# Convolution-attention expert layers, then a recurrent, sparse-attention and MLP block

A Trainium2 kernel in Tile, and a series of changes to it. Each change is traced through the code, then its result is given.

Two layers of gated convolution, attention and routed experts run first, then a block with a recurrence, sparse attention and an MLP. Most projections go through `ws` or `as_`: `wload` brings a weight block into `raw` by a sync-queue DMA, the scalar engine copies it to `hi`, the vector engine writes the remainder `lo`, and three products (hi·hi, hi·lo, lo·hi) accumulate in PSUM. The depthwise convolution is a generator chained into `self.bg`; `behind` advances it one tap per step inside `wload` and the attention loop, and `norm_silu` runs at `i == 5` after `self.behind(4 * CK)` has drained it. Semaphores derived from the tile accesses in program order connect the engines, and pools with a fixed number of slots per tag bound the buffers.

## The inputs

The reference program's inputs, by name, type and shape:

~~~text
x: float32 [1, 256, 1024]
p: float32 [2, 1, 256, 256]
norm_mix: float32 [2, 1024]
w_in: float32 [2, 1024, 4608]
w_dw: float32 [2, 31, 512]
b_dw: float32 [2, 512]
ln_conv_g: float32 [2, 512]
ln_conv_b: float32 [2, 512]
w_attn_out: float32 [2, 512, 1024]
w_conv_out: float32 [2, 512, 1024]
b_conv_out: float32 [2, 1024]
w_out: float32 [2, 1024, 1024]
norm_ffn: float32 [2, 1024]
w_route_group: float32 [2, 1024, 4]
b_route_group: float32 [2, 4]
w_route_expert: float32 [2, 1024, 32]
b_route_expert: float32 [2, 32]
w_exp_gate: float32 [2, 32, 1024, 512]
w_exp_up: float32 [2, 32, 1024, 512]
w_exp_down: float32 [2, 32, 512, 1024]
norm_ple: float32 [2, 1024]
w_ple_proj: float32 [2, 256, 1024]
w_ple_gate: float32 [2, 1024, 1024]
norm_final: float32 [1024]
norm_mix_2: float32 [1, 1024]
w_in_2: float32 [1, 1024, 7344]
conv_w_2: float32 [1, 4, 1344]
conv_b_2: float32 [1, 1344]
gate_a_w_2: float32 [1, 4, 336, 336]
gate_a_b_2: float32 [1, 4, 336]
gate_x_w_2: float32 [1, 4, 336, 336]
gate_x_b_2: float32 [1, 4, 336]
lru_lambda_2: float32 [1, 1344]
phi_k_pe_2: float32 [1, 32, 64]
phi_k_w1_2: float32 [1, 2048, 256]
phi_k_w2_2: float32 [1, 256, 64]
phi_v_pe_2: float32 [1, 32, 64]
phi_v_w1_2: float32 [1, 2048, 256]
phi_v_w2_2: float32 [1, 256, 64]
q_norm_2: float32 [1, 64]
kc_norm_2: float32 [1, 64]
ks_norm_2: float32 [1, 64]
kw_norm_2: float32 [1, 64]
rel_bias_2: float32 [32, 16]
proj_a_2: float32 [1, 1344, 1024]
proj_b_2: float32 [1, 1024, 1024]
w_out_2: float32 [1, 1024, 1024]
norm_mlp_2: float32 [1, 1024]
w_mlp_in_2: float32 [1, 1024, 4096]
w_mlp_out_2: float32 [1, 4096, 1024]
~~~

## The kernel

This version passes the check below. Parts that the changes do not touch are left out, as marked.

~~~python
import itertools
import math
from contextlib import ExitStack
import numpy as np
import concourse.bass as bass
import concourse.tile as tile
from concourse import mybir
from concourse._compat import with_exitstack
F32 = mybir.dt.float32
F32R = mybir.dt.float32r
I32 = mybir.dt.int32
U32 = mybir.dt.uint32
AF = mybir.ActivationFunctionType
ALU = mybir.AluOpType
AX = mybir.AxisListType
PSUM = bass.MemoryType.PSUM
DRAM = bass.MemoryType.DRAM
P = 128
T = 256
D = 1024
KD = D // P
DEPTH = 2
EPS = 1e-6
NH = 8
HD = 64
CK = 31
NE = 32
EF = 512
CAP = 32
NQ = NE // 4
PLE = 256
RW = 112
RC = 12
D_RNN = 1344
NX = 11
NH2 = 16
NG = 4
NC_ = 15
BIG = 1e30
MR_BUFS = 15
WP, WQ = 4, 3
NACC = 4
RING0, RING1 = 15, 20
BG, BGH = 4, 5
KR = 2
NG1 = 2
NY = 1
RQ = lambda nc: nc.scalar
NL = 3
CHUNKS = (256, 256, 256, 128, 128)
NPRE = 4
AHEAD = (6, 8, 10, 12, 14, 16)
TCARGS = dict(schedule_with_timeline_sim=True)
C_ID, C_ONE, C_COS, C_SIN, C_MASK, C_TRI, C_J, C_IOTA = 0, 128, 256, 512, 768, 1152, 1280, 1408
C_COLS = 1408 + 64
FLEN = 512
def _consts():
# ... lines 58 to 60 left out
    inv = np.power(np.float32(10000.0), -np.arange(0, HD, 2, dtype=np.float32) / np.float32(HD)).astype(np.float32)
    ang = np.arange(T, dtype=np.float32)[None, :] * inv[:, None]
    c[:, C_COS:C_COS + T] = np.tile(np.cos(ang), (4, 1))
    c[:, C_SIN:C_SIN + T] = np.tile(np.sin(ang), (4, 1))
    def lnmult(q, k):
        d = q[:, None] - k[None, :]
        cnt = (d <= 128) * 1 + ((d % 4 == 0) & (d <= 512)) + ((d % 16 == 0) & (d <= 2048))
        cnt = np.where(d >= 0, cnt, 0)
        return np.where(cnt > 0, 8.0 * np.log(np.maximum(cnt, 1)), -8.0 * BIG)
# ... lines 70 to 76 left out
def _buckets():
    c = np.zeros((33, FLEN), np.float32)
    dist = 255 - np.arange(FLEN)
    dd = np.maximum(dist, 0)
    df = np.maximum(dd.astype(np.float32), np.float32(1.0))
    large = 16 + (np.log(df / np.float32(16)) / np.float32(math.log(8.0)) * np.float32(16)).astype(np.int32)
    large = np.minimum(large, 31)
    b = np.where(dd < 16, dd, large)
    b = np.where(dist < 0, 32, b)
    c[b, np.arange(FLEN)] = 1.0
    return c
VEC, RV, NV = {}, {}, {}
BIGW = ["x", "p", "w_in", "w_attn_out", "w_conv_out", "w_out", "w_route_group", "w_route_expert", "b_route_group",
# ... lines 90 to 92 left out
def host_arrays(inp):
# ... lines 94 to 96 left out
    def cols(reg, items, p):
        got, n = [], 0
        for key, v in items:
            m = np.ascontiguousarray(v).reshape(-1, p).T
            reg[key] = n
            n += m.shape[1]
            got.append(m)
        return np.ascontiguousarray(np.concatenate(got, 1))
    it = []
    for l in range(inp["norm_mix"].shape[0]):
        for nm in ("norm_mix", "norm_ffn", "norm_ple", "b_conv_out", "ln_conv_g", "ln_conv_b", "b_dw"):
            it.append(((nm, l), inp[nm][l]))
        it.append((("w_dw", l), np.ascontiguousarray(inp["w_dw"][l].reshape(CK, 4, P).transpose(1, 0, 2))))
    it.append((("norm_final", 0), inp["norm_final"]))
    it.append((("norm_mix_2", 0), inp["norm_mix_2"][0]))
    it.append((("norm_mlp_2", 0), inp["norm_mlp_2"][0]))
    out["vec"] = cols(VEC, it, P)
    out["rv"] = cols(RV, [(nm, inp[nm][0]) for nm in ("gate_a_b_2", "gate_x_b_2", "lru_lambda_2")], RW)
    it = [(nm, np.concatenate([inp[nm][0]] * 2)) for nm in ("q_norm_2", "ks_norm_2", "kw_norm_2", "kc_norm_2")]
# ... lines 116 to 119 left out
class Kern:
    def __init__(self, ctx, tc, a, out):
        self.tc, self.nc, self.a, self.out, self.ctx = tc, tc.nc, a, out, ctx
        self.uid = 0
        self.bg = iter(())
        ec = ctx.enter_context
        self.cp = ec(tc.tile_pool(name="cp", bufs=1))
        self.wp = ec(tc.tile_pool(name="wp", bufs=WP))
        self.wq = ec(tc.tile_pool(name="wq", bufs=WQ))
        self.sm = ec(tc.tile_pool(name="sm", bufs=2))
        self.acc = ec(tc.tile_pool(name="acc", bufs=NACC, space=PSUM))
        self.aux = ec(tc.tile_pool(name="aux", bufs=8 - NACC, space=PSUM))
        self.hp = ec(tc.tile_pool(name="hp", bufs=3))
        self.loads, self.gates = [], ()
        self.dr = ec(tc.tile_pool(name="dr", bufs=1, space=DRAM))
    def n(self, s="t"):
        self.uid += 1
        return f"{s}_{self.uid}"
    def ps(self, pool=None):
        return (pool or self.acc).tile([P, 512], F32, tag="ps", name=self.n("ps"))
    def h8(self, dt=F32):
        return self.hp.tile([P, 2 * D], dt, tag="h8", name=self.n("h8"))
    def new_hT(self, get=None):
        self.hT = [(get or self.h8)(F32R).rearrange("p (k t) -> p k t", k=KD) for _ in range(2)]
    def new_hn(self):
        self.hn = self.h8().rearrange("p (t d) -> p t d", t=2)
    def slot(self, dt=F32):
        return self.mr.tile([P, 2 * D], dt, tag="mw", name=self.n("mw"))
    def held(self, dt=F32):
        t = self.slot(dt)
        self.nc.gpsimd.memset(t[:, 0:1].bitcast(F32), 0.0)
        return t
    def mm(self, out, lhsT, rhs, start, stop):
        return self.nc.tensor.matmul(out, lhsT, rhs, start=start, stop=stop)
    def sub(self, lo, src, hi):
        self.nc.vector.tensor_tensor(lo, src, hi.bitcast(F32), op=ALU.subtract)
    def behind(self, n):
        for _ in range(n):
            next(self.bg, None)
    def split(self, hi, lo, src):
        self.nc.scalar.copy(hi, src)
        self.nc.vector.tensor_tensor(lo, src, hi.bitcast(F32), op=ALU.subtract)
    def wload(self, src, kp, nk, ncol, perm=None, p0=0):
        nc = self.nc
        raw = self.wp.tile([P, 1024], F32, tag="raw", name=self.n("raw"))
        ps = slice(p0, p0 + kp)
        v = raw[ps, :nk * ncol].rearrange("p (k n) -> p k n", k=nk)
        if isinstance(src, list):
            h = kp // len(src)
            for i, sr in enumerate(src):
                nc.sync.dma_start(v[i * h:(i + 1) * h], sr)
        elif isinstance(src, tuple):
            w = ncol // len(src)
            for i, sr in enumerate(src):
                nc.sync.dma_start(v[:, :, i * w:(i + 1) * w], sr)
        else:
            self.loads.append(nc.sync.dma_start(v, src))
            if len(self.loads) in self.gates:
                with self.tc.issue_after(self.loads[-1].ins):
                    self.ahead.append([self.epiece(*self.first_piece(len(self.ahead)), self.mr, "mw")])
        hi = self.wq.tile([P, 1024], F32R, tag="whi", name=self.n("whi"))
        lo = self.wq.tile([P, 1024], F32R, tag="wlo", name=self.n("wlo"))
        if perm is None:
            hv, lv = hi[ps, :nk * ncol], lo[ps, :nk * ncol]
            nc.scalar.copy(hv, raw[ps, :nk * ncol])
            self.sub(lv, raw[ps, :nk * ncol], hv)
        else:
            f = lambda t: t[:, :nk * ncol].rearrange("p (k s h j) -> p k s h j", k=nk, s=2, h=4)
            g = v.rearrange("p k (h s j) -> p k s h j", h=4, s=2)
            for s in range(2):
                nc.scalar.copy(f(hi)[:, :, s], g[:, :, s])
                self.sub(f(lo)[:, :, s], g[:, :, s], f(hi)[:, :, s])
        self.behind(BG)
        r = "p (k n) -> p k n"
        return (hi[ps, :nk * ncol].rearrange(r, k=nk), lo[ps, :nk * ncol].rearrange(r, k=nk))
    def wsrc(self, w, c0, ncol, kp, r0, nk):
        return w[r0:r0 + kp * nk, c0:c0 + ncol].rearrange("(k p) n -> p k n", p=kp)
    def ws(self, w, c0, ncol, M, act, sink, kp=P, nkp=4, perm=None, nk=None, src=None, tail=0):
        nk = nk or w.shape[0] // kp
        nc_ = ncol // M
        ps = self.ps()
        pv = ps[:M, :nc_ * T].rearrange("p (c t) -> p c t", c=nc_)
        parts = [(k0, min(nkp, nk - k0)) for k0 in range(0, nk, nkp)] + [(nk, 1)] * (tail > 0)
        for k0, n_k in parts:
            if k0 == nk:
                wv = self.wload(self.wsrc(w, c0, ncol, tail, nk * kp, 1), tail, 1, ncol, p0=P - tail)
            elif src is None:
                wv = self.wload(self.wsrc(w, c0, ncol, kp, k0 * kp, n_k), kp, n_k, ncol, perm)
            else:
                wv = self.wload(src(k0, n_k), kp, n_k, ncol, perm)
            last = k0 == parts[-1][0]
            for n, (i, j) in enumerate(((0, 0), (0, 1), (1, 0))):
                for c in range(nc_):
                    for k in range(n_k):
                        kk = k0 + k
                        self.mm(pv[:, c], wv[i][:, k, c * M:(c + 1) * M], act(j, kk), c == 0 and kk == 0 and n == 0,
                                last and c == nc_ - 1 and k == n_k - 1 and n == 2)
        sink(c0 // ncol, pv)
    def as_(self, w, c0, ncol, act, sink, nkp=2):
        nk = w.shape[0] // P
        pss = [self.ps() for _ in range(2)]
        for k0 in range(0, nk, nkp):
            wv = self.wload(self.wsrc(w, c0, ncol, P, k0 * P, nkp), P, nkp, ncol)
            for n, (j, i) in enumerate(((0, 0), (1, 0), (0, 1))):
                for tt in range(2):
                    for k in range(nkp):
                        kk = k0 + k
                        self.mm(pss[tt][:, :ncol], act(j, kk)[:, tt * P:(tt + 1) * P], wv[i][:, k, :],
                                kk == 0 and n == 0, kk == nk - 1 and n == 2)
        for tt in range(2):
            sink(tt, pss[tt][:, :ncol])
    def rstd(self, r, ss, inv_n, w):
        nc = self.nc
        ms = self.sm.tile([P, 32], F32, tag="ms", name=self.n("ms"))
        nc.vector.tensor_scalar(ms[:, :w], ss, inv_n, EPS, op0=ALU.mult, op1=ALU.add)
        nc.gpsimd.tensor_tensor(r, ms[:, :w], self.nhalf[:, :w], op=ALU.pow)
    def sq_part(self, i, src, c0, cw, tag="ss", vector=False):
        nc = self.nc
        if i == 0:
            self.ss = self.sm.tile([P, 4, 2], F32, tag=tag, name=self.n("ss"))
        for tt in range(2):
            junk = self.sm.tile([P, 512], F32, tag="junk", bufs=1, name=self.n("junk"))
            xs, acc = src[:, tt, c0:c0 + cw], self.ss[:, i, tt:tt + 1]
            if vector:
                nc.vector.tensor_tensor_reduce(out=junk[:, :cw], in0=xs, in1=xs, scale=1.0, scalar=0.0, op0=ALU.mult, op1=ALU.add, accum_out=acc)
            else:
                nc.scalar.activation(junk[:, :cw], xs, AF.Square, accum_out=acc)
    def ssq(self, n):
        nc = self.nc
        r = self.sm.tile([P, 2], F32, tag="r", name=self.n("r"))
        for i in range(1, n):
            nc.vector.tensor_tensor(self.ss[:, 0], self.ss[:, 0], self.ss[:, i], op=ALU.add)
        self.rstd(r, self.ss[:, 0], 1.0 / D, 2)
        return r
    def row(self, r):
        nc = self.nc
        dg = self.sm.tile([P, 512], F32, tag="junk", bufs=1, name=self.n("dg"))
        ps = self.ps(self.aux)
        for tt in range(2):
            nc.vector.tensor_scalar_mul(dg[:, tt * P:(tt + 1) * P], self.ident, r[:, tt:tt + 1])
            self.mm(ps[:, tt * P:(tt + 1) * P], self.ones, dg[:, tt * P:(tt + 1) * P], True, True)
        return ps
    def row_sb(self, r):
        rb = self.sm.tile([P, T], F32, tag="rB", bufs=1, name=self.n("rB"))
        self.nc.scalar.copy(rb, self.row(r)[:, :T])
        return rb
    def scale_hn(self, r):
        nc = self.nc
        nc.vector.tensor_scalar_mul(self.hn[:, 0, :], self.x[:, 0, :], r[:, 0:1])
        nc.scalar.activation(self.hn[:, 1, :], self.x[:, 1, :], AF.Copy, scale=r[:, 1:2])
    def turn(self, src, gcol, dst=None, kps=(0, 1, 2, 3), kds=None, plus=None):
        nc = self.nc
        for kds in [kds] if kds else [(2 * kp, 2 * kp + 1) for kp in kps]:
            ps = self.ps(self.aux)
            if plus is not None:
                parts = [(j, tt) for j in range(2) for tt in range(2)]
                for n in range(2):
                    for j, tt in parts:
                        w = plus[:, tt, j * P:(j + 1) * P] if n else src[:, tt, kds[j] * P:(kds[j] + 1) * P]
                        self.mm(ps[:, j * T + tt * P:j * T + (tt + 1) * P], w, self.ident, n == 0 and j + tt == 0, n == 1 and j + tt == 2)
            for j, kd in enumerate(kds if plus is None else ()):
                for tt in range(2):
                    self.turned = nc.tensor.transpose(ps[:, j * T + tt * P:j * T + (tt + 1) * P], src[:, tt, kd * P:(kd + 1) * P], self.ident)
            for j, kd in enumerate(kds):
                pj, g = ps[:, j * T:(j + 1) * T], self.vec[:, gcol + kd:gcol + kd + 1]
                if dst is not None:
                    if j == 0:
                        nc.vector.tensor_scalar_mul(dst[:, kd, :], pj, g)
                    else:
                        nc.scalar.activation(dst[:, kd, :], pj, AF.Copy, scale=g)
                else:
                    nc.scalar.activation(self.hT[0][:, kd, :], pj, AF.Copy, scale=g)
                    nc.vector.scalar_tensor_tensor(self.hT[1][:, kd, :], pj, g, self.hT[0][:, kd, :].bitcast(F32),
                                                   op0=ALU.mult, op1=ALU.subtract)
    def setup(self):
        nc, a, cp = self.nc, self.a, self.cp
        self.x = cp.tile([P, 2, D], F32, name="x")
# ... lines 297 to 299 left out
        cst = cp.tile([P, C_COLS], F32, name="cst")
        nc.scalar.dma_start(cst[:, :2 * P], a["consts"][:, :2 * P])
        self.vec = cp.tile([P, a["vec"].shape[1]], F32, name="vec")
# ... lines 303 to 314 left out
        self.nhalf = cp.tile([P, 32], F32, name="nhalf")
        nc.vector.memset(self.nhalf, -0.5)
        self.ones512 = cp.tile([P, P], F32, name="ones512")
        nc.vector.memset(self.ones512, 1.0 / 512.0)
        self.rv = cp.tile([RW, a["rv"].shape[1]], F32, name="rv")
        self.nv = cp.tile([P, a["nv"].shape[1]], F32, name="nv")
        self.spc = cp.tile([RW, 5, RC], F32, name="spc")
        g = VEC["norm_mix_2", 0]
        gf = VEC["norm_final", 0]
        nc.vector.tensor_tensor(self.vec[:, g:g + KD], self.vec[:, g:g + KD], self.vec[:, gf:gf + KD], op=ALU.mult)
        for l in range(DEPTH):
            w0 = VEC["w_dw", l]
            nc.vector.tensor_scalar_mul(self.vec[:, w0:w0 + 4 * CK], self.vec[:, w0:w0 + 4 * CK], 0.5)
            g0 = VEC["ln_conv_g", l]
            nc.vector.tensor_scalar_mul(self.vec[:, g0:g0 + 8], self.vec[:, g0:g0 + 8], 0.5)
    def layer(self, l):
        nc, tc, a = self.nc, self.tc, self.a
        vec = self.vec
        self.l = l
        w_in = a["w_in"][l]
# ... lines 335 to 342 left out
        rB2 = rB.unsqueeze(1).to_broadcast([P, 2, T])
        self.loads, self.ahead, self.gates = [], [], AHEAD
        with tc.tile_pool(name=f"d1_{l}", bufs=1) as dp:
            s8 = self.slot
            r4 = lambda t, o=0: t[:, o:o + 4 * T].rearrange("p (c t) -> p c t", c=4)
            r8 = lambda t: t[:, :8 * T].rearrange("p (c t) -> p c t", c=8)
            u = s8()[:, :4 * (T + CK - 1)].rearrange("p (c t) -> p c t", c=4)
            nc.gpsimd.memset(u[:, :, :CK - 1], 0.0)
            dB = s8()
            thc = r4(dB)
            quarter = lambda i: dB[:, i * 512:(i + 1) * 512].rearrange("p (c t) -> p c t", c=2)
            vcs = s8()
            cacc = r4(vcs)
            v = vcs[:, 4 * T:8 * T].rearrange("p (t n) -> p t n", t=2)
            w0, bd = VEC["w_dw", l], VEC["b_dw", l]
            def sink_cg(c, ps):
                c = 2 * (c - 8)
                th = thc[:, c:c + 2, :]
                nc.vector.tensor_tensor(th, ps, rB2, op=ALU.mult)
                nc.scalar.activation(th, th, AF.Tanh, scale=0.5)
                nc.vector.scalar_tensor_tensor(th, th, 1.0, rB2, op0=ALU.add, op1=ALU.mult)
            def sink_cu(c, ps):
                c = 2 * (c - 6)
                nc.vector.tensor_tensor(u[:, c:c + 2, CK - 1:], thc[:, c:c + 2, :], ps, op=ALU.mult)
            def conv(cs):
                for c in cs:
                    wc = w0 + c * CK
                    nc.vector.tensor_scalar(cacc[:, c, :], u[:, c, 0:T], vec[:, wc:wc + 1], vec[:, bd + c:bd + c + 1], op0=ALU.mult, op1=ALU.add)
                    yield
                    for j in range(1, CK):
                        nc.vector.scalar_tensor_tensor(cacc[:, c, :], u[:, c, j:j + T], vec[:, wc + j:wc + j + 1], cacc[:, c, :],
                                                       op0=ALU.mult, op1=ALU.add)
                        yield
            for i in range(2):
                self.ws(w_in, 2048 + 256 * i, 256, P, act, sink_cg)
                if l == 0 and i == 1:
                    with tc.issue_after(self.loads[5].ins):
                        nc.sync.dma_start(self.cst[:, 2 * P:], a["consts"][:, 2 * P:])
                        nc.sync.dma_start(self.rv, a["rv"])
                        nc.sync.dma_start(self.nv, a["nv"])
                self.ws(w_in, 1536 + 256 * i, 256, P, act, sink_cu)
                self.bg = itertools.chain(self.bg, conv((2 * i, 2 * i + 1)))
            def norm_silu():
                pm = self.ps(self.aux)
                for c in range(4):
                    self.mm(pm[:, :T], self.ones512, cacc[:, c, :], c == 0, c == 3)
                for c in range(4):
                    nc.vector.tensor_tensor(cacc[:, c, :], cacc[:, c, :], pm[:, :T], op=ALU.subtract)
                    nc.scalar.activation(thc[:, c, :], cacc[:, c, :], AF.Square)
                pcol = self.ps(self.aux)
                for tt in range(2):
                    for c in range(4):
                        self.mm(pcol[:, tt:tt + 1], thc[:, c, tt * P:(tt + 1) * P], self.ones[:, 0:1], c == 0, c == 3)
                rc = self.sm.tile([P, 2], F32, tag="rc", name=self.n("rc"))
                self.rstd(rc, pcol[:, 0:2], 1.0 / 512.0, 2)
                pv = self.row(rc)
                g0 = VEC["ln_conv_g", l]
                b0 = VEC["ln_conv_b", l]
                cv = [r4(cvs, i * 4 * T) for i in range(2)]
                for c in range(4):
                    nc.vector.tensor_tensor(cacc[:, c, :], cacc[:, c, :], pv[:, :T], op=ALU.mult)
                    nc.vector.tensor_scalar(cacc[:, c, :], cacc[:, c, :], vec[:, g0 + c:g0 + c + 1], vec[:, b0 + c:b0 + c + 1],
                                            op0=ALU.mult, op1=ALU.add)
                    nc.scalar.activation(thc[:, c, :], cacc[:, c, :], AF.Tanh)
                    nc.vector.scalar_tensor_tensor(cacc[:, c, :], thc[:, c, :], 1.0, cacc[:, c, :], op0=ALU.add, op1=ALU.mult)
                    self.split(cv[0][:, c, :], cv[1][:, c, :], cacc[:, c, :])
                return cv
            qk = {}
            rq = r8(s8())
            cosr = dp.tile([P, T], F32, name="cosr")
            sinr = dp.tile([P, T], F32, name="sinr")
            nc.vector.tensor_tensor(cosr, self.cos, rB, op=ALU.mult)
            nc.vector.tensor_tensor(sinr, self.sin, rB, op=ALU.mult)
            for grp in range(2):
                for nm, base in (("q", 0), ("k", 512)):
                    def sink_r(c, ps, key=(nm, grp)):
                        i = 2 * len(qk)
                        tc_, ts_ = quarter((2 + i) % 4), quarter((3 + i) % 4)
                        nc.vector.tensor_tensor(tc_, ps, cosr.unsqueeze(1).to_broadcast([P, 2, T]), op=ALU.mult)
                        nc.vector.tensor_tensor(ts_, ps, sinr.unsqueeze(1).to_broadcast([P, 2, T]), op=ALU.mult)
                        o1, o2 = rq[:, i], rq[:, i + 1]
                        nc.gpsimd.tensor_tensor(o1, tc_[:, 0], ts_[:, 1], op=ALU.subtract)
                        nc.gpsimd.tensor_tensor(o2, ts_[:, 0], tc_[:, 1], op=ALU.add)
                        qk[key] = (o1, o2)
                    self.ws(w_in, base + 256 * grp, 256, P, act, sink_r, perm=True)
            self.as_(w_in, 1024, 512, act, lambda tt, ps: nc.scalar.activation(v[:, tt, :], ps, AF.Copy, scale=r[:, tt:tt + 1]))
            oTs = s8(F32R)
            cvs = self.held(F32R)
# ... lines 431 to 435 left out
            nm_ = dp.tile([P, NH, 2], F32, name="nm")
            den = dp.tile([P, NH, 2], F32, name="den")
            rows = ((0, 0, P), (1, P, T))
            for hp in range(NH // 2):
                hs = (2 * hp, 2 * hp + 1)
                g = hp // 2
                q1, q2 = qk["q", g]
                k1, k2 = qk["k", g]
                pss = [self.ps(self.aux) for _ in hs]
                for tt, o, n in rows:
                    for i, (qq, kk) in enumerate(((q1, k1), (q2, k2))):
                        for j, h in enumerate(hs):
                            r = 32 * (h % 4)
                            self.mm(pss[j][:, o:o + n], qq[r:r + 32, tt * P:(tt + 1) * P], kk[r:r + 32, :n], i == 0, i == 1)
                ss = []
                for j, h in enumerate(hs):
                    s = part((2 * hp + j) % 4)
                    for tt, o, n in rows:
                        nc.vector.tensor_tensor_reduce(out=s[:, o:o + n], in0=pss[j][:, o:o + n], in1=self.mask[:, o:o + n], scale=-0.125,
                                                       scalar=3e38, op0=ALU.add, op1=ALU.min, accum_out=nm_[:, h, tt:tt + 1])
                    for tt, o, n in rows:
                        nc.scalar.activation(s[:, o:o + n], s[:, o:o + n], AF.Exp, bias=nm_[:, h, tt:tt + 1], scale=-1.0,
                                             accum_out=den[:, h, tt:tt + 1])
                    ss.append(s)
                d2_ = den[:, hs[0]:hs[0] + 2, :]
                nc.vector.reciprocal(d2_, d2_)
                pTs = []
                for j, h in enumerate(hs):
                    s = ss[j]
                    for tt, o, n in rows:
                        nc.scalar.activation(s[:, o:o + n], s[:, o:o + n], AF.Copy, scale=den[:, h, tt:tt + 1])
                    pt = self.ps(self.aux)
                    for b in range(3):
# ... lines 469 to 472 left out
                po = self.ps(self.aux)
                for j, h in enumerate(hs):
                    self.mm(po[64 * j:64 * j + 64, 0:T], v[:, 0, h * HD:(h + 1) * HD], pTs[j][:, 0:T], True, False)
                for j, h in enumerate(hs):
                    self.mm(po[64 * j:64 * j + 64, P:T], v[:, 1, h * HD:(h + 1) * HD], pTs[j][:, T:T + P], False, True)
                self.split(oT[0][:, hp, :], oT[1][:, hp, :], po[:, :T])
                self.behind(BGH)
            def sink_g(c, ps):
                c -= 10
                dst = tha if c < 4 else thb
                d = dst[:, 2 * (c % 4):2 * (c % 4) + 2, :]
                nc.vector.tensor_tensor(d, ps, rB2, op=ALU.mult)
                nc.scalar.activation(d, d, AF.Tanh, scale=0.5)
            for i in range(8):
                self.ws(w_in, 2560 + 256 * i, 256, P, act, sink_g)
                if i == 5:
                    self.behind(4 * CK)
                    cv = norm_silu()
            mg = self.hT
            def sink_a(c, ps):
                t = tha[:, 2 * c:2 * c + 2, :]
                nc.vector.scalar_tensor_tensor(t, t, 1.0, ps, op0=ALU.add, op1=ALU.mult)
            bo = VEC["b_conv_out", l]
            def sink_b(c, ps):
                wb = dA[:, c % 2 * 512:c % 2 * 512 + 512].rearrange("p (c t) -> p c t", c=2)
                for i in range(2):
                    nc.scalar.activation(wb[:, i], ps[:, i], AF.Identity, bias=vec[:, bo + 2 * c + i:bo + 2 * c + i + 1])
                tb, ta = thb[:, 2 * c:2 * c + 2, :], tha[:, 2 * c:2 * c + 2, :]
                nc.vector.scalar_tensor_tensor(tb, tb, 1.0, wb, op0=ALU.add, op1=ALU.mult)
                nc.vector.tensor_tensor(ta, ta, tb, op=ALU.add)
                self.split(mg[0][:, 2 * c:2 * c + 2, :], mg[1][:, 2 * c:2 * c + 2, :], ta)
            for i in range(4):
                self.ws(a["w_attn_out"][l], 256 * i, 256, P, lambda j, k: oT[j][:, k, :], sink_a)
            for i in range(4):
                self.ws(a["w_conv_out"][l], 256 * i, 256, P, lambda j, k: cv[j][:, k, :], sink_b)
            for i in range(4):
                cs = slice(i * 256, (i + 1) * 256)
                def sink_o(tt, ps, cs=cs):
                    xs = self.x[:, tt, cs]
                    nc.vector.scalar_tensor_tensor(xs, ps, 0.5, xs, op0=ALU.mult, op1=ALU.add)
                self.as_(a["w_out"][l], i * 256, 256, lambda j, k: mg[j][:, k, :], sink_o, 4)
# ... lines 514 to 517 left out
    def route(self, l, mp):
        nc, a = self.nc, self.a
        wr = mp.tile([P, KD, 36], F32, name="wr")
        nc.gpsimd.dma_start(wr[:, :, 32:36], a["w_route_group"][l].rearrange("(k p) n -> p k n", p=P))
        nc.gpsimd.dma_start(wr[:, :, 0:32], a["w_route_expert"][l].rearrange("(k p) n -> p k n", p=P))
        br = mp.tile([P, 36], F32, name="br")
# ... lines 524 to 526 left out
        lg = mp.tile([P, 2, 40], F32, name="lg")
        mg = mp.tile([P, 2, 8], F32, name="mg")
        mx = mp.tile([P, 2, 8], F32, name="mx")
        mi = mp.tile([P, 2, 8], U32, name="mi")
        mf = mp.tile([P, 2, 8], F32, name="mf")
        iot = self.iota
        A = mp.tile([P, 2, NE], F32, name="A")
        E2 = mp.tile([P, 2, NE, 2], F32, name="E2")
        gE, e2 = E2[:, :, :, 0], E2[:, :, :, 1]
        posm = mp.tile([P, 2, NE], F32, name="posm")
        posr = mp.tile([P, 2, NE], F32, name="posr")
        pen = mp.tile([P, 2, 4], F32, name="pen")
        sc = mp.tile([P, 2, 8], F32, name="sc")
# ... lines 540 to 542 left out
        def logits(ks):
            for k in ks:
                for tt in range(2):
                    self.mm(pls[tt][:, :36], self.xT[:, k, tt * P:(tt + 1) * P], wr[:, k, :], k == 0, k == KD - 1)
# ... lines 547 to 575 left out
        def gates():
# ... lines 577 to 588 left out
            cnt = mp.tile([P, NE], F32, name="cnt")
            nc.vector.tensor_copy(cnt, pc[:, :NE])
            nc.gpsimd.tensor_copy(posr, posm)
            rmax = mp.tile([P, 8], F32, name="rmax")
# ... lines 593 to 596 left out
            ri = mp.tile([P, 1], I32, name="ri")
            nc.vector.tensor_copy(ri, cm[:, 0:1])
            return ri
        return posm, posr, gE, gates
    def quad(self, l, q, posm, gE, extra=False, hook=None):
        hd = self.quad_in(l, q, posm, gE, extra, hook)
        for c0 in (0, 512):
            self.quad_out((hd,), c0, 512)
    def quad_in(self, l, q, posm, gE, extra=False, hook=None):
# ... lines 606 to 608 left out
        CW = 256 if extra else 512
# ... lines 610 to 643 left out
        G, U = self.ps(), self.ps()
        def gather(ks):
            ps = self.ps(self.aux)
            for j, k in enumerate(ks):
                for tt in range(2):
                    self.mm(ps[:, j * P:(j + 1) * P], self.hn[:, tt, k * P:(k + 1) * P], sel2[:, tt, :], tt == 0, tt == 1)
            k, n = ks[0], len(ks)
            nc.vector.tensor_tensor(xg[:, k:k + n, :], ps[:, :n * P].rearrange("p (k s) -> p k s", k=n),
                                    self.vec[:, gcol + k:gcol + k + n].unsqueeze(2).to_broadcast([P, n, P]), op=ALU.mult)
# ... lines 653 to 687 left out
    def first_piece(self, i):
        w = self.a[("w_exp_gate", "w_exp_up")[i % 2] if i < 2 * KD else "w_exp_down"][self.l, 0:4]
        return (w, i // 2, 0, EF) if i < 2 * KD else (w, i % 4, EF * ((i - 2 * KD) // 4), EF)
    def epiece(self, w, k, c0, cw, pool, tag, t=None, queue=None):
        n = 1024 if tag in ("raw", "whi", "wlo") else 2 * D
        t = pool.tile([P, n], F32, tag=tag, name=self.n(tag)) if t is None else t
        t = t[:, :4 * cw].rearrange("p (e f) -> p e f", e=4)
        (queue or self.nc.sync).dma_start(t, w[:, k * P:(k + 1) * P, c0:c0 + cw].rearrange("e p f -> p e f"))
        return 0, cw, t
    def quad_out(self, hds, d0, dw, pool=None):
# ... lines 698 to 701 left out
        for i, (wk, gT, piece, CW) in enumerate(hds):
            hTt = wk[:, 512:1024].rearrange("p (f s) -> p f s", f=4)
            Y = self.ps(pool)
# ... lines 705 to 720 left out
    def moe_ple(self, l):
        nc, tc, a = self.nc, self.tc, self.a
        self.npiece, self.gates, self.ny = 0, (), 0
        with tc.tile_pool(name=f"m1_{l}", bufs=1) as mp:
# ... lines 725 to 729 left out
            wvs = {}
            def ple_k(kks, after=None):
                last = None
                for hf in range(2):
# ... lines 734 to 746 left out
            def first():
                with tc.issue_after(self.selw.ins):
                    got.append(gates())
# ... lines 750 to 787 left out
            rh = self.sm.tile([P, 2], F32, tag="rh2", name=self.n("rh2"))
# ... lines 789 to 828 left out
    def final_norm(self, ssx, ssy):
# ... lines 830 to 832 left out
        r = self.sm.tile([P, 12], F32, tag="r8", bufs=1, name=self.n("r8"))
# ... lines 834 to 843 left out
    def block1(self):
        nc, tc = self.nc, self.tc
        with tc.tile_pool(name="mr", bufs=MR_BUFS) as mr:
            self.mr = mr
            for l in range(DEPTH):
                self.layer(l)
                self.moe_ple(l)
    def block2_const(self):
# ... lines 852 to 875 left out
        tb = self.wp.tile([P, 1024], F32, tag="raw", name=self.n("raw"))
        rb = self.sm.tile([33, NH2], F32, tag="rb", bufs=1, name="rb")
# ... lines 878 to 884 left out
        self.scr = self.dr.tile([NH2, FLEN], F32, name="scr")
        nc.gpsimd.dma_start(self.scr, eb)
    def block2(self):
# ... lines 888 to 892 left out
        p1 = oc.enter_context(tc.tile_pool(name="b2p", bufs=1))
        rv, nv, spc = self.rv, self.nv, self.spc
        vv = p1.tile([P, 2, 2, 256], F32, name="vv")
# ... lines 896 to 898 left out
        HK = p1.tile([P, NH2, T], F32, name="HK")
        ya = [p1.tile([P, NX, T], F32R, name=f"ya{i}") for i in range(2)]
        cw, cb = NV["conv_w_2"], NV["conv_b_2"]
        ba, bx = (RV[k] for k in ("gate_a_b_2", "gate_x_b_2"))
        with tc.tile_pool(name="rn", bufs=1) as rp, tc.tile_pool(name="rn2", bufs=2) as r2:
            urs = rp.tile([P, RC * (T + 3)], F32, name="ur")
            ur = urs[:, :NX * (T + 3)].rearrange("p (c t) -> p c t", c=NX)
            IX = urs[:RW].rearrange("p (c t) -> p c t", c=RC)[:, :, 3:]
            xr = rp.tile([RW, RC, T], F32, name="xr")
            Aa = rp.tile([RW, RC, T], F32, name="Aa")
            W2s = rp.tile([P, RC * T], F32, name="W2")
            W2 = W2s[:RW].rearrange("p (c t) -> p c t", c=RC)
            xc = W2s[:, :NX * T].rearrange("p (c t) -> p c t", c=NX)
            yg = rp.tile([P, NX, T], F32, name="yg")
            nc.gpsimd.memset(ur[:, :, 0:3], 0.0)
            sx, sh = (self.dr.tile([D_RNN, T], F32, name=nm) for nm in ("sx", "sh"))
            half = D_RNN - (NX - 1) * P
            def conv(c, n, ps):
                nc.vector.tensor_tensor(ur[:n, c, 3:], ps, rB[:n], op=ALU.mult)
                nc.vector.tensor_scalar(xc[:n, c, :], ur[:n, c, 0:T], nv[:n, cw + c:cw + c + 1], nv[:n, cb + c:cb + c + 1], op0=ALU.mult, op1=ALU.add)
                for j in range(1, 4):
                    nc.vector.scalar_tensor_tensor(xc[:n, c, :], ur[:n, c, j:j + T], nv[:n, cw + NX * j + c:cw + NX * j + c + 1], xc[:n, c, :],
                                                   op0=ALU.mult, op1=ALU.add)
            def sink_u(c, ps):
                c *= 2
                for i in range(2):
                    conv(c + i, P, ps[:, i])
                RQ(nc).dma_start(sx[c * P:(c + 2) * P].rearrange("(c p) t -> p c t", p=P), xc[:, c:c + 2, :])
            def sink_t(c, ps):
                conv(NX - 1, half, ps[:half, 0])
                RQ(nc).dma_start(sx[(NX - 1) * P:D_RNN], xc[:half, NX - 1, :])
                nc.vector.tensor_tensor(yg[half:, NX - 1, :], ps[half:, 0], rB[half:], op=ALU.mult)
            def sink_ug(c, ps):
                nc.vector.tensor_tensor(yg[:, 2 * c:2 * c + 2, :], ps, rB2, op=ALU.mult)
# ... lines 933 to 942 left out
            for b in range(4):
                xh = r2.tile([RW, 3, T], F32R, tag="xh", name=self.n("xh"))
                xl = r2.tile([RW, 3, T], F32R, tag="xl", name=self.n("xl"))
# ... lines 946 to 949 left out
                for o in range(3):
# ... lines 951 to 957 left out
                    th = r2.tile([RW, T], F32, tag="th", name=self.n("th"))
# ... lines 959 to 963 left out
                a2 = r2.tile([RW, 3, T], F32, tag="a2", bufs=1, name=self.n("a2"))
# ... lines 965 to 971 left out
            def sink_g(c, ps):
                dst = gate_out[c // 4]
                d = dst[:, 2 * (c % 4):2 * (c % 4) + 2, :]
                nc.vector.tensor_tensor(d, ps, rB2, op=ALU.mult)
                nc.scalar.activation(d, d, AF.Tanh, scale=0.5)
# ... lines 977 to 995 left out
        with tc.tile_pool(name="ns1", bufs=1) as sp_, tc.tile_pool(name="ns2", bufs=2) as s2p, tc.tile_pool(name="ns3", bufs=4) as s3p:
            s8 = lambda dt=F32: sp_.tile([P, 2080], dt, tag="s8", bufs=4, name=self.n("s8"))
# ... lines 998 to 1001 left out
            kT = sp_.tile([P, 2, 2, T], F32, name="kT")
            gt = sp_.tile([48, T], F32, name="gt")
            gr = sp_.tile([P, 2, 48], F32, name="gr")
            def hstd(src, nh, tt=None):
                sq = s2p.tile([P, 8, HD], F32, tag="sq", bufs=1, name=self.n("sq"))
                nc.scalar.activation(sq[:, :nh], src, AF.Square)
                ss = self.sm.tile([P, 8], F32, tag="ssh", name=self.n("ssh"))
                nc.vector.tensor_reduce(ss[:, :nh], sq[:, :nh], axis=AX.X, op=ALU.add)
                r = self.sm.tile([P, 8], F32, tag="rh", name=self.n("rh"))
                if tt is None:
                    self.rstd(r[:, :nh], ss[:, :nh], 1.0 / HD, nh)
                else:
                    self.rstd(r[:, :nh], ss[:, :nh], rq[:, tt:tt + 1], nh)
                    nc.vector.tensor_scalar_mul(r[:, :nh], r[:, :nh], rr[:, tt:tt + 1])
                return r
            nc.gpsimd.memset(zc[64:128, :, :, T - 1:T], 0.0)
            def sink_c(c, ps):
                kv = c
                for gg in range(2):
                    src, rb = ps[64 * gg:64 * gg + 64], rB2[64 * gg:64 * gg + 64]
                    nc.vector.tensor_tensor(zc[0:64, kv, gg::2, 0:T], src, rb, op=ALU.mult)
                    nc.vector.tensor_tensor(zc[64:128, kv, gg::2, 0:T - 1], src[:, :, 1:T], rb[:, :, 1:T], op=ALU.mult)
# ... lines 1024 to 1026 left out
            kcb = sp_.tile([P, 2, 32], F32, name="kcb")
            nc.gpsimd.memset(kcb, 0.0)
            vc_ = sp_.tile([P, HD], F32, name="vcc")
            hid = sp_.tile([P, 2, 2, NG, 32], F32, name="hid")
            nc.gpsimd.memset(hid, 0.0)
            w2 = sp_.tile([P, 2, 2, HD], F32, name="w2")
            hs_ = sp_.tile([P, 256], F32, name="hs")
# ... lines 1034 to 1038 left out
            def phi_step(jq):
                wv = []
                for nm in phi:
                    raw = self.wp.tile([P, 1024], F32, tag="raw", name=self.n("raw"))
                    wv.append(raw.rearrange("p (k n) -> p k n", k=4))
                    nc.sync.dma_start(wv[-1], a[nm + "_w1_2"][0, jq * 512:(jq + 1) * 512, :].rearrange("(k p) n -> p k n", p=P))
                for j4 in range(4):
                    j = 4 * jq + j4
                    zps = []
                    for kv, nm in enumerate(phi):
                        pe = NV[nm + "_pe_2"]
                        zp = s3p.tile([P, NG, NC_], F32, tag="zp", name=self.n("zp"))
# ... lines 1051 to 1055 left out
                def sink_q(tt, ps, i=i):
                    d = qn[:, tt, 4 * i:4 * i + 4].rearrange("p r s d -> p s r d")
                    src = ps.rearrange("p (h d) -> p h d", h=8)
                    r = hstd(src, 8, tt)
                    for s in range(2):
                        nc.vector.tensor_tensor(d[:, s], src[:, 4 * s:4 * s + 4], r[:, 4 * s:4 * s + 4].unsqueeze(2).to_broadcast([P, 4, HD]), op=ALU.mult)
# ... lines 1062 to 1069 left out
            for i in range(2):
                kn = s2p.tile([P, 2, 256], F32, tag="kn", name=self.n("kn"))
                def sink_k(tt, ps, i=i, kn=kn):
                    src = ps[:, 0:256].rearrange("p (g d) -> p g d", g=4)
                    r = hstd(src, 4, tt)
                    nc.vector.tensor_tensor(kn[:, tt].rearrange("p (g d) -> p g d", g=4), src, r[:, :4].unsqueeze(2).to_broadcast([P, 4, HD]), op=ALU.mult)
                    nc.scalar.activation(vv[:, tt, i, :], ps[:, 256:512], AF.Copy, scale=rr[:, tt:tt + 1])
# ... lines 1077 to 1097 left out
            kcn = sp_.tile([P, 2, HD], F32, name="kcn")
# ... lines 1099 to 1107 left out
            def sink_gn(c, ps):
                nc.vector.tensor_tensor(gt, ps[:, 0], rB[:48], op=ALU.mult)
                nc.scalar.activation(gt, gt, AF.Tanh, scale=0.5)
                nc.vector.tensor_scalar(gt, gt, 1.0, 0.5, op0=ALU.add, op1=ALU.mult)
# ... lines 1112 to 1115 left out
            gs = sp_.tile([P, 2, 48], F32, name="gs")
# ... lines 1117 to 1120 left out
            pc = sp_.tile([P, 2, 4, NG, 32], F32, name="pc")
            nc.gpsimd.memset(pc, 0.0)
            nm_c = sp_.tile([P, 2, 16], F32, name="nmc")
            dn_c = sp_.tile([P, 2, 16], F32, name="dnc")
            scT = sp_.tile([P, 2, T], F32, name="scT")
# ... lines 1126 to 1152 left out
            pcT = sp_.tile([P, 4, T], F32, name="pcT")
# ... lines 1154 to 1159 left out
            nm = sp_.tile([P, NH2, 4], F32, name="nm2")
            den = sp_.tile([P, NH2, 4], F32, name="den2")
            for c in range(8):
                cp_, r = c // 4, c % 4
                heads = [(8 * cp_ + 4 * j + r, 2 * cp_ + j, 64 * j) for j in range(2)]
                ss = [s3p.tile([P, 3 * T], F32, tag="s2", name=self.n("s2")) for _ in heads]
# ... lines 1166 to 1182 left out
                for j, (h, g, o) in enumerate(heads):
# ... lines 1184 to 1190 left out
                    pT = s2p.tile([P, 2, 3 * P], F32, tag="pT2", name=self.n("pT2"))
# ... lines 1192 to 1213 left out
            def sink_a(c, ps):
                t = tha[:, 2 * c:2 * c + 2, :]
                nc.vector.scalar_tensor_tensor(t, t, 1.0, ps, op0=ALU.add, op1=ALU.mult)
            mg = self.hT
            def sink_b(c, ps):
                tb, ta = thb[:, 2 * c:2 * c + 2, :], tha[:, 2 * c:2 * c + 2, :]
                nc.vector.scalar_tensor_tensor(tb, tb, 1.0, ps, op0=ALU.add, op1=ALU.mult)
                nc.vector.tensor_tensor(ta, ta, tb, op=ALU.add)
                self.split(mg[0][:, 2 * c:2 * c + 2, :], mg[1][:, 2 * c:2 * c + 2, :], ta)
# ... lines 1223 to 1229 left out
                def sink_o(tt, ps, hf=hf):
                    xs = self.x[:, tt, hf * 512:(hf + 1) * 512]
                    nc.vector.scalar_tensor_tensor(xs, ps, 0.5, xs, op0=ALU.mult, op1=ALU.add)
# ... lines 1233 to 1237 left out
        with tc.tile_pool(name="ml", bufs=1) as ml, tc.tile_pool(name="ml2", bufs=2) as ml2:
            zT = [ml.tile([P, 32, T], F32R, name=f"zT{i}") for i in range(2)]
            r = self.ssq(2)
            rr = self.sm.tile([P, 2], F32, tag="rh2", name=self.n("rr"))
            nc.vector.tensor_tensor(rr, r, r, op=ALU.mult)
            def sink_z(c, ps):
                c *= 2
                rl = ml2.tile([P, 2, T], F32, tag="rl", name=self.n("rl"))
                nc.scalar.activation(rl, ps, AF.Relu)
                nc.vector.tensor_tensor(rl, rl, ps, op=ALU.mult)
                self.split(zT[0][:, c:c + 2, :], zT[1][:, c:c + 2, :], rl)
            for i in range(16):
                self.ws(a["w_mlp_in_2"][0], 256 * i, 256, P, act, sink_z)
            for hf in range(2):
                def sink_m(tt, ps, hf=hf):
                    o = ml2.tile([P, 512], F32, tag="o", name=self.n("o"))
                    nc.vector.scalar_tensor_tensor(o, ps, rr[:, tt:tt + 1], self.x[:, tt, hf * 512:(hf + 1) * 512], op0=ALU.mult, op1=ALU.add)
                    nc.sync.dma_start(self.out[0, tt * P:(tt + 1) * P, hf * 512:(hf + 1) * 512], o)
                self.as_(a["w_mlp_out_2"][0], hf * 512, 512, lambda j, k: zT[j][:, k, :], sink_m)
@with_exitstack
def kernel_body(ctx, tc, a, out):
    k = Kern(ctx, tc, a, out)
    k.setup()
    k.block1()
    k.block2()
_INS = ["x", "p", "norm_mix", "w_in", "w_dw", "b_dw", "ln_conv_g", "ln_conv_b", "w_attn_out", "w_conv_out",
# ... lines 1264 to 1269 left out
_OUTS = [((1, 256, 1024), "float32")]
def kernel(**inputs):
# ... lines 1272 to 1276 left out
    for name, a in host.items():
        a = np.ascontiguousarray(a)
        arrays[f"in_{name}_dram"] = a
        args[name] = nc.dram_tensor(f"in_{name}_dram", a.shape, mybir.dt.from_np(a.dtype), kind="ExternalInput").ap()
    shape, dtype = _OUTS[0]
    out = nc.dram_tensor("out_0_dram", shape, mybir.dt.from_np(np.dtype(dtype)), kind="ExternalOutput").ap()
# ... lines 1283 to 1287 left out
~~~

## The check

Each version is built for the chip and then run in the instruction-level simulator with its race detector on. The run must end, and the outputs must be finite and agree with the reference within bounds. A version can fail by a data race (a PSUM bank conflict among them), a semaphore race, a deadlock, NaN or inf, wrong values, a read of memory that it has not written, or a refusal by the build. The simulator fills memory that was never written with NaN and refuses most reads of bytes that still belong to an earlier tile. Tile gives a tile its slot at its first write; tiles of one tag take their slots in the order in which the code first writes them, while other ready work may be reordered; a deadlock over slots is found when the kernel is built.

## Change 1, to the kernel above

~~~diff
--- before.py
+++ after.py
@@ -1,4 +1,3 @@
-import itertools
 import math
 from contextlib import ExitStack
 import numpy as np
@@ -41,7 +40,7 @@
 WP, WQ = 4, 3
 NACC = 4
 RING0, RING1 = 15, 20
-BG, BGH = 4, 5
+SPLIT, SPLIT1 = "DP", "PD"
 KR = 2
 NG1 = 2
 NY = 1
@@ -121,7 +120,8 @@
     def __init__(self, ctx, tc, a, out):
         self.tc, self.nc, self.a, self.out, self.ctx = tc, tc.nc, a, out, ctx
         self.uid = 0
-        self.bg = iter(())
+        self.nlo = 0
+        self.split_by = SPLIT
         ec = ctx.enter_context
         self.cp = ec(tc.tile_pool(name="cp", bufs=1))
         self.wp = ec(tc.tile_pool(name="wp", bufs=WP))
@@ -152,10 +152,10 @@
     def mm(self, out, lhsT, rhs, start, stop):
         return self.nc.tensor.matmul(out, lhsT, rhs, start=start, stop=stop)
     def sub(self, lo, src, hi):
-        self.nc.vector.tensor_tensor(lo, src, hi.bitcast(F32), op=ALU.subtract)
-    def behind(self, n):
-        for _ in range(n):
-            next(self.bg, None)
+        nc = self.nc
+        self.nlo += 1
+        eng = nc.gpsimd if self.split_by[self.nlo % len(self.split_by)] == "P" else nc.vector
+        eng.tensor_tensor(lo, src, hi.bitcast(F32), op=ALU.subtract)
     def split(self, hi, lo, src):
         self.nc.scalar.copy(hi, src)
         self.nc.vector.tensor_tensor(lo, src, hi.bitcast(F32), op=ALU.subtract)
@@ -189,7 +189,6 @@
             for s in range(2):
                 nc.scalar.copy(f(hi)[:, :, s], g[:, :, s])
                 self.sub(f(lo)[:, :, s], g[:, :, s], f(hi)[:, :, s])
-        self.behind(BG)
         r = "p (k n) -> p k n"
         return (hi[ps, :nk * ncol].rearrange(r, k=nk), lo[ps, :nk * ncol].rearrange(r, k=nk))
     def wsrc(self, w, c0, ncol, kp, r0, nk):
@@ -208,8 +207,8 @@
             else:
                 wv = self.wload(src(k0, n_k), kp, n_k, ncol, perm)
             last = k0 == parts[-1][0]
-            for n, (i, j) in enumerate(((0, 0), (0, 1), (1, 0))):
-                for c in range(nc_):
+            for c in range(nc_):
+                for n, (i, j) in enumerate(((0, 0), (0, 1), (1, 0))):
                     for k in range(n_k):
                         kk = k0 + k
                         self.mm(pv[:, c], wv[i][:, k, c * M:(c + 1) * M], act(j, kk), c == 0 and kk == 0 and n == 0,
@@ -343,6 +342,7 @@
         rB2 = rB.unsqueeze(1).to_broadcast([P, 2, T])
         self.loads, self.ahead, self.gates = [], [], AHEAD
         with tc.tile_pool(name=f"d1_{l}", bufs=1) as dp:
+            self.split_by = SPLIT1
             s8 = self.slot
             r4 = lambda t, o=0: t[:, o:o + 4 * T].rearrange("p (c t) -> p c t", c=4)
             r8 = lambda t: t[:, :8 * T].rearrange("p (c t) -> p c t", c=8)
@@ -364,15 +364,6 @@
             def sink_cu(c, ps):
                 c = 2 * (c - 6)
                 nc.vector.tensor_tensor(u[:, c:c + 2, CK - 1:], thc[:, c:c + 2, :], ps, op=ALU.mult)
-            def conv(cs):
-                for c in cs:
-                    wc = w0 + c * CK
-                    nc.vector.tensor_scalar(cacc[:, c, :], u[:, c, 0:T], vec[:, wc:wc + 1], vec[:, bd + c:bd + c + 1], op0=ALU.mult, op1=ALU.add)
-                    yield
-                    for j in range(1, CK):
-                        nc.vector.scalar_tensor_tensor(cacc[:, c, :], u[:, c, j:j + T], vec[:, wc + j:wc + j + 1], cacc[:, c, :],
-                                                       op0=ALU.mult, op1=ALU.add)
-                        yield
             for i in range(2):
                 self.ws(w_in, 2048 + 256 * i, 256, P, act, sink_cg)
                 if l == 0 and i == 1:
@@ -381,7 +372,13 @@
                         nc.sync.dma_start(self.rv, a["rv"])
                         nc.sync.dma_start(self.nv, a["nv"])
                 self.ws(w_in, 1536 + 256 * i, 256, P, act, sink_cu)
-                self.bg = itertools.chain(self.bg, conv((2 * i, 2 * i + 1)))
+            def conv(cs):
+                for c in cs:
+                    wc = w0 + c * CK
+                    nc.vector.tensor_scalar(cacc[:, c, :], u[:, c, 0:T], vec[:, wc:wc + 1], vec[:, bd + c:bd + c + 1], op0=ALU.mult, op1=ALU.add)
+                    for j in range(1, CK):
+                        nc.vector.scalar_tensor_tensor(cacc[:, c, :], u[:, c, j:j + T], vec[:, wc + j:wc + j + 1], cacc[:, c, :],
+                                                       op0=ALU.mult, op1=ALU.add)
             def norm_silu():
                 pm = self.ps(self.aux)
                 for c in range(4):
@@ -407,6 +404,7 @@
                     nc.vector.scalar_tensor_tensor(cacc[:, c, :], thc[:, c, :], 1.0, cacc[:, c, :], op0=ALU.add, op1=ALU.mult)
                     self.split(cv[0][:, c, :], cv[1][:, c, :], cacc[:, c, :])
                 return cv
+            conv(range(4))
             qk = {}
             rq = r8(s8())
             cosr = dp.tile([P, T], F32, name="cosr")
@@ -437,6 +435,8 @@
             den = dp.tile([P, NH, 2], F32, name="den")
             rows = ((0, 0, P), (1, P, T))
             for hp in range(NH // 2):
+                if hp == 3:
+                    cv = norm_silu()
                 hs = (2 * hp, 2 * hp + 1)
                 g = hp // 2
                 q1, q2 = qk["q", g]
@@ -476,7 +476,6 @@
                 for j, h in enumerate(hs):
                     self.mm(po[64 * j:64 * j + 64, P:T], v[:, 1, h * HD:(h + 1) * HD], pTs[j][:, T:T + P], False, True)
                 self.split(oT[0][:, hp, :], oT[1][:, hp, :], po[:, :T])
-                self.behind(BGH)
             def sink_g(c, ps):
                 c -= 10
                 dst = tha if c < 4 else thb
@@ -485,9 +484,7 @@
                 nc.scalar.activation(d, d, AF.Tanh, scale=0.5)
             for i in range(8):
                 self.ws(w_in, 2560 + 256 * i, 256, P, act, sink_g)
-                if i == 5:
-                    self.behind(4 * CK)
-                    cv = norm_silu()
+            self.split_by = SPLIT
             mg = self.hT
             def sink_a(c, ps):
                 t = tha[:, 2 * c:2 * c + 2, :]
~~~

This change issues the convolution at once instead of in background steps, moves `norm_silu()` to `hp == 3`, alternates `sub` between two engines and makes `c` the outer matmul loop in `ws`. Two things are to be checked: whether each column group of `pv` starts from its own first product under the one start flag, and whether `cacc` is complete and `thc` free when `norm_silu()` runs.

With `M` = 128 and `ncol` = 256, `pv` has two groups of 256 fp32 columns, together one 2 KiB bank. The start flag is set only for `c == 0 and kk == 0 and n == 0`, the first matmul issued. The Trainium skill's page "PSUM — Partial Sum Buffer" says that this flag clears the written-bits of the whole bank, and that a later matmul without it overwrites where the bit is clear. Group 0 sets bits only on its own columns, so the first product of group 1 overwrites and the rest add. The stop condition still names the last matmul.

`conv` now has no `yield`, so `conv(range(4))` issues all 4 × 31 = 124 taps there, after `sink_cu` has written `u[:, 0:2]` and `u[:, 2:4]` and ahead of `hp == 3`. `thc` is the first half of `dB`. `sink_r` uses those columns as quarters, and its two gpsimd operations move the products into `rq` before the attention loop. The tracked overlap makes the `Square` writes wait for those reads. `cvs`, which `norm_silu` fills, is claimed by `held` ahead of the loop. In `wload`, `sub` touches only SBUF tiles, so either engine may run it.

Verdict: it passes the check.

Result: the version passed the check.

## Change 2, on top of change 1

~~~diff
--- before.py
+++ after.py
@@ -219,10 +219,10 @@
         pss = [self.ps() for _ in range(2)]
         for k0 in range(0, nk, nkp):
             wv = self.wload(self.wsrc(w, c0, ncol, P, k0 * P, nkp), P, nkp, ncol)
-            for n, (j, i) in enumerate(((0, 0), (1, 0), (0, 1))):
-                for tt in range(2):
-                    for k in range(nkp):
-                        kk = k0 + k
+            for tt in range(2):
+                for k in range(nkp):
+                    kk = k0 + k
+                    for n, (j, i) in enumerate(((0, 0), (0, 1), (1, 0))):
                         self.mm(pss[tt][:, :ncol], act(j, kk)[:, tt * P:(tt + 1) * P], wv[i][:, k, :],
                                 kk == 0 and n == 0, kk == nk - 1 and n == 2)
         for tt in range(2):
@@ -264,8 +264,9 @@
         return rb
     def scale_hn(self, r):
         nc = self.nc
-        nc.vector.tensor_scalar_mul(self.hn[:, 0, :], self.x[:, 0, :], r[:, 0:1])
-        nc.scalar.activation(self.hn[:, 1, :], self.x[:, 1, :], AF.Copy, scale=r[:, 1:2])
+        hn, x = (t.rearrange("q t (k p) -> q t p k", k=KD) if n else t.rearrange("q t (p k) -> q t p k", k=KD) for n, t in ((1, self.hn), (0, self.x)))
+        nc.vector.tensor_scalar_mul(hn[:, 0], x[:, 0], r[:, 0:1])
+        nc.scalar.activation(hn[:, 1], x[:, 1], AF.Copy, scale=r[:, 1:2])
     def turn(self, src, gcol, dst=None, kps=(0, 1, 2, 3), kds=None, plus=None):
         nc = self.nc
         for kds in [kds] if kds else [(2 * kp, 2 * kp + 1) for kp in kps]:
~~~

This change makes the three split products the innermost loop in `as_` and has `scale_hn` write `self.hn` through rearranged views of `self.hn` and `self.x`. Two things are to be checked: whether each `pss[tt]` gets its start flag on its first matmul only, and whether the column order of `self.hn` matches the weight rows of `wsrc` and the gains in `self.vec`.

In `as_` each `pss[tt]` is its own PSUM tile of one bank. For each `tt` the condition `kk == 0 and n == 0` is true once, at `k0` = 0, `k` = 0 and the first pair, which is the first matmul into that tile. The three pairs are the same set, so this place holds.

In `scale_hn` the view of `self.hn` is `"q t (k p) -> q t p k"` and that of `self.x` is `"q t (p k) -> q t p k"`, both with `k=KD` = 8. Hence column 128k + p of `self.hn` receives column 8p + k of `self.x`. `gather` takes `self.hn[:, tt, k * P:(k + 1) * P]`, which puts column 128k + p on partition p, and multiplies by `self.vec[:, gcol + k:gcol + k + n]`. `cols` built that vector with `reshape(-1, p).T`, so the gain there belongs to feature 128k + p. `wsrc` with `"(k p) n -> p k n"` and the row slice in `epiece` use row 128k + p too.

8p + k equals 128k + p only for features 0 and 1023. The other 1022 meet the wrong gain and weight row.

Verdict: it gives wrong values.

Result: the version gave wrong values.

~~~text
output 0 (1, 256, 1024): relative error 5.652e-01 (under 2e-2 is asked for); farthest at (0, 86, 335): 4.232685565948486 for -0.8980845212936401
~~~

## Change 3, on top of change 1

~~~diff
--- before.py
+++ after.py
@@ -219,10 +219,10 @@
         pss = [self.ps() for _ in range(2)]
         for k0 in range(0, nk, nkp):
             wv = self.wload(self.wsrc(w, c0, ncol, P, k0 * P, nkp), P, nkp, ncol)
-            for n, (j, i) in enumerate(((0, 0), (1, 0), (0, 1))):
-                for tt in range(2):
-                    for k in range(nkp):
-                        kk = k0 + k
+            for tt in range(2):
+                for k in range(nkp):
+                    kk = k0 + k
+                    for n, (j, i) in enumerate(((0, 0), (0, 1), (1, 0))):
                         self.mm(pss[tt][:, :ncol], act(j, kk)[:, tt * P:(tt + 1) * P], wv[i][:, k, :],
                                 kk == 0 and n == 0, kk == nk - 1 and n == 2)
         for tt in range(2):
~~~

This change reorders the matmul loops of `as_` so that `tt` is outermost and the three split products are innermost, with their pairs listed in another order. Two things are to be checked: whether each `pss[tt]` gets its start flag on its first matmul only, and whether the pairs `(j, i)` still give each of the three products of `act` and `wv` exactly once.

`pss = [self.ps() for _ in range(2)]` gives each `tt` a separate `[P, 512]` fp32 tile, which is one PSUM bank. The flag `kk == 0 and n == 0` is true once for each `tt`. In the new order that matmul has `k0` = 0, `k` = 0 and the first pair, and nothing is issued into the tile before it. With `nk` = 8 and `nkp` = 2 a tile receives 4 × 2 × 3 = 24 matmuls, and `kk == nk - 1 and n == 2` names the 24th. Starting `pss[1]` after the first block of `pss[0]` clears only the bank of `pss[1]`.

The pairs are unpacked as `(j, i)`, where `j` selects the half of `act` and `i` the half of `wv`. The former list was (0,0), (1,0), (0,1); the new one is (0,0), (0,1), (1,0). Both hold hi·hi, hi·lo and lo·hi once. `act(j, kk)` and `wv[i][:, k, :]` still share one `kk`, and both `tt` passes read the weight block before the next `wload` in program order. Only the order of the sum changes.

Verdict: it passes the check.

Result: the version passed the check.

## Change 4, to the kernel above

~~~diff
--- before.py
+++ after.py
@@ -220,10 +220,10 @@
         pss = [self.ps() for _ in range(2)]
         for k0 in range(0, nk, nkp):
             wv = self.wload(self.wsrc(w, c0, ncol, P, k0 * P, nkp), P, nkp, ncol)
-            for n, (j, i) in enumerate(((0, 0), (1, 0), (0, 1))):
-                for tt in range(2):
-                    for k in range(nkp):
-                        kk = k0 + k
+            for tt in range(2):
+                for k in range(nkp):
+                    kk = k0 + k
+                    for n, (j, i) in enumerate(((0, 0), (0, 1), (1, 0))):
                         self.mm(pss[tt][:, :ncol], act(j, kk)[:, tt * P:(tt + 1) * P], wv[i][:, k, :],
                                 kk == 0 and n == 0, kk == nk - 1 and n == 2)
         for tt in range(2):
~~~

This change reorders the loops of `as_` so that each `tt` runs through its `k` blocks in turn and issues the three split products of a block together. Two things are to be checked: whether the products in the new `(j, i)` order are the same three as before, and whether the start and stop flags fall on the first and last matmul into each `pss[tt]`.

The loop variable pair is `(j, i)`: `act(j, kk)` picks the activation half and `wv[i][:, k, :]` the weight half. The former order was (0,0), (1,0), (0,1), and the new one is (0,0), (0,1), (1,0). Each list has hi·hi, lo·hi and hi·lo once, and every `kk` from `k0` to `k0 + nkp - 1` meets all three for both values of `tt`. The sum has the same terms.

`pss[0]` and `pss[1]` are separate tiles of `[P, 512]` fp32, one bank each, so a start flag in one leaves the other alone. `kk == 0 and n == 0` occurs once per `tt`, at the first block, first `k` and first pair, and no earlier matmul goes into that tile. `kk == nk - 1 and n == 2` is the final matmul of that tile: with `nk` = 8 and `nkp` = 2 it is number 24 of 24. `wload` is still called once per `k0` outside the reordered loops, so `self.behind(BG)` advances the convolution by the same 16 taps in the projection that fills `v`, and the drain ahead of `norm_silu` is unaffected.

Verdict: it passes the check.

Result: the version passed the check.
